# A change to a kernel

A Trainium2 kernel in raw Bass. Each change is traced through the code before it is run; then its result is given, and at the end why.

## The inputs

From the reference program:

~~~python
D_MODEL = 1024
BATCH = 1
SEQ = 512
DEPTH = 2
MIX_WIDTH = D_MODEL
MLA_HEADS = 8
MLA_NOPE_DIM = 64
MLA_ROPE_DIM = 32
MLA_V_DIM = 64
MLA_Q_LORA = 384
MLA_KV_LORA = 256
MLA_WIDTH = MLA_HEADS * MLA_V_DIM
ROPE_THETA = 10000.0
Q_BLOCK = 128
CONV_CH = MIX_WIDTH - MLA_WIDTH
CONV_GROUPS = 8
CONV_K = 31
IN_COLS = MLA_Q_LORA + MLA_KV_LORA + MLA_ROPE_DIM + 2 * CONV_CH
D_FF = 2816
FFN_CONV_K = 3
EPS = 1e-6
N_MIXERS = 2
N_SSD_LAYERS = (DEPTH + 1) // 2
N_HGRN_LAYERS = DEPTH // 2
SSD_EXPAND = 2
SSD_D_INNER = SSD_EXPAND * D_MODEL
SSD_HEAD_DIM = 64
SSD_N_HEADS = SSD_D_INNER // SSD_HEAD_DIM
SSD_N_GROUPS = 4
SSD_HEADS_PER_GROUP = SSD_N_HEADS // SSD_N_GROUPS
SSD_D_STATE = 128
SSD_CONV_WIDTH = 4
SSD_CHUNK = 128
SSD_BC_DIM = SSD_N_GROUPS * SSD_D_STATE
SSD_CONV_DIM = SSD_D_INNER + 2 * SSD_BC_DIM
SSD_IN_DIM = SSD_D_INNER + SSD_CONV_DIM + SSD_N_HEADS
HGRN_EXPAND = 128
HGRN_N_HEADS = D_MODEL // HGRN_EXPAND
HGRN_HEAD_V = D_MODEL // HGRN_N_HEADS
def setup_inputs(seed=0):
    out = dict(first_inputs(seed))
    for name, value in second_inputs(seed + 1).items():
        if name != "x":
            out[name + "_2"] = value
    return out
def setup_inputs(seed=0):
    import zlib
    import numpy as np
    out = dict(_drawn_inputs(seed))
    spreads = {}
    factors = {'g_mix': 8.0,
     'g_q': 8.0,
     'g_kv': 8.0,
     'b_dw_conv': 4.575,
     'g_conv_ln': 8.0,
     'b_conv_ln': 8.0,
     'g_ffn': 4.776,
     'b_dw_ffn': 4.981,
     'g_final': 2.945,
     'ssd_conv_b_2': 6.57,
     'ssd_d_2': 8.0,
     'ssd_norm_w_2': 8.0,
     'hgrn_norm_w_2': 8.0}
    for name, (base, spread) in spreads.items():
        noise = np.random.default_rng([zlib.crc32(name.encode()), seed]).standard_normal(out[name].shape)
        drawn = base * np.exp(spread * noise) if base else spread * noise
        out[name] = __import__('jax').numpy.asarray(drawn.astype(out[name].dtype))
    for name, factor in factors.items():
        out[name] = (out[name] * factor).astype(out[name].dtype)
    return out
~~~

## The kernel

This version passes the check below. Parts that the changes do not touch are left out, as marked.

~~~python
import math
from contextlib import ExitStack
import numpy as np
import concourse.bass as bass
from concourse import mybir
F32 = mybir.dt.float32
F32R = mybir.dt.float32r
I32 = mybir.dt.int32
U8 = mybir.dt.uint8
ALU = mybir.AluOpType
ACT = mybir.ActivationFunctionType
AX = mybir.AxisListType.X
P = 128
S = 512
TT = S // P
D = 1024
KD = D // P
DEPTH = 2
HEADS, NOPE, ROPE, VDIM = 8, 64, 32, 64
QK = NOPE + ROPE
Q_LORA, KV_LORA = 384, 256
KQ, KKV = Q_LORA // P, KV_LORA // P
CONV_CH, CONV_K = 512, 31
CT = CONV_CH // P
CPAD = CONV_K // 2
D_FF = 2816
FT = D_FF // P
# ... lines 28 to 32 left out
GN = 0
PL = GN + 8 * (DEPTH + 1)
L_GQ, L_GKV = 0, KQ
L_CW = L_GKV + KKV
L_CB = L_CW + CT * CONV_K
L_LG = L_CB + CT
L_LB = L_LG + CT
L_GF = L_LB + CT
L_FW = L_GF + KD
L_FB = L_FW + 2 * FT * 3
LPC = L_FB + 2 * FT
C_INVF = PL + DEPTH * LPC
C_PH, C_SG = C_INVF + 1, C_INVF + 2
ALPHA = (2.0 * DEPTH) ** 0.25
EPS2 = 1e-5
GROUPS, SH, HD, STATE, SCONV = 4, 32, 64, 128, 4
GH = SH // GROUPS
DI = SH * HD
# ... lines 51 to 59 left out
C_DTB = C_SG + 1
# ... lines 61 to 71 left out
T_KV, T_Q, T_KR = 4, 6, 9
W_O_ORDER = [(0, 0), (0, 2), (0, 4), (1, 0), (1, 2), (1, 4), (0, 6), (1, 6)]
W_O_BANK = [1, 2, 3, 4, 0, 5, 1, 2]
VW = VDIM + 1
# ... lines 76 to 82 stand in the diff
LBLK = W_IN + W_KV + W_UQ + W_O + W_UP + W_DN
O_KV = W_IN
# ... lines 85 to 92 left out
B_DT = 0
# ... lines 94 to 104 left out
A_Q = A_K + HEADS // 2
A_WO = A_Q + HEADS
A_UP = A_WO + KD
A_DN = A_UP + 2 * FT
A_ALL = A_DN + KD
X_DT = DEPTH * A_ALL
# ... lines 111 to 134 left out
def program(nc, xT, wts, prm_d, pos_d, ident_d, tri_d, lev_d, pT, out):
    es = ExitStack()
    with es:
# ... lines 138 to 140 left out
        def at(name, shape, dt=F32, off=None):
            size = int(np.prod(shape[1:])) * mybir.dt.size(dt)
            if off is None:
                off = top[0]
                top[0] += (size + 31) // 32 * 32
            return nc.alloc_sbuf_tensor_at(name, shape, dt, offset=off), off
        w_raw, _ = at("w_raw", [P, R, BLK])
        w_hi, _ = at("w_hi", [P, R, BLK], F32R)
        w_lo, _ = at("w_lo", [P, R, BLK], F32R)
        xres, _ = at("xres", [P, KD, S])
        x_hi, o_xhi = at("x_hi", [P, KD, S], F32R)
        x_lo, o_xlo = at("x_lo", [P, KD, S], F32R)
        ident, _ = at("ident", [P, P])
        ones, _ = at("ones", [P, P])
        rope_cs, o_rope = at("rope_cs", [P, S])
        rstd, _ = at("rstd", [P, S])
        root, o_root = at("root", [P, S])
        ssum, o_ssum = at("ssum", [P, S])
        sq, o_sq = at("sq", [P, 2, S])
        ones_r, o_onr = at("ones_r", [P, P], F32R)
# ... lines 161 to 168 stand in the diff
        rowm, _ = at("rowm", [P, 2, TT], F32, o_lbt)
        ecol, _ = at("ecol", [P, 2, 1], F32, o_lbt + 32)
        ebias, _ = at("ebias", [P, 2, 1], F32, o_lbt + 64)
        top[0] = (top[0] + 127) // 128 * 128
        big = top[0]
        v_sb, _ = at("v_sb", [P, TT, HEADS, VW], F32, o_xhi)
        o_sb, _ = at("o_sb", [P, 2, TT, P], F32, o_xhi + TT * HEADS * VW * 4)
        p_t, _ = at("p_t", [P, 2, TT, S], F32, o_xlo)
        k_hi, _ = at("k_hi", [P, HEADS, S], F32R)
        k_lo, _ = at("k_lo", [P, HEADS, S], F32R)
        upad, o_up = at("upad", [P, CT, S + 2 * CPAD])
        top[0] = (top[0] + 127) // 128 * 128
        yconv, o_yc = at("yconv", [P, CT, S])
        u_hi, o_uhi = at("u_hi", [P, CT, S], F32R)
        u_lo, _ = at("u_lo", [P, CT, S], F32R)
        kvf, _ = at("kvf", [P, KKV, S], F32, o_uhi)
        cqf, _ = at("cqf", [P, KQ, S], F32, o_uhi + 2 * 2048)
        cq_hi, o_cq = at("cq_hi", [P, KQ, S], F32R)
        raw_a, _ = at("raw_a", [P, KD + 3, S], F32R, o_cq)
        raw_b, _ = at("raw_b", [P, KD - 3, S], F32R, o_up)
        raw_hi = [raw_a[:, m, :] for m in range(KD)]
        raw_lo = [raw_a[:, KD + m, :] if m < 3 else raw_b[:, m - 3, :] for m in range(KD)]
        cq_lo, _ = at("cq_lo", [P, KQ, S], F32R)
        kv_hi, _ = at("kv_hi", [P, KKV, S], F32R)
        kv_lo, _ = at("kv_lo", [P, KKV, S], F32R)
        mrow, _ = at("mrow", [P, 2, S], F32R, o_uhi)
        ptmp, _ = at("ptmp", [P, 2, S], F32, o_uhi + 10240)
        q_hi, o_qhi = at("q_hi", [P, 2, S], F32R)
        q_lo, _ = at("q_lo", [P, 2, S], F32R)
        a_sb, _ = at("a_sb", [P, S], F32, o_qhi)
        g_sb, _ = at("g_sb", [P, S], F32, o_qhi + 2048)
        sg_sb, _ = at("sg_sb", [P, S], F32, o_qhi + 4096)
        qf, _ = at("qf", [P, S])
        wtmp, _ = at("wtmp", [P, S], F32, o_yc + 3 * 2048)
        krlo, _ = at("krlo", [P, S], F32R, o_qhi + 6144)
        mixer_end = top[0]
        top[0] = big
        f_hi, _ = at("f_hi", [P, FT, S], F32R)
        f_lo, _ = at("f_lo", [P, FT, S], F32R)
        xn, _ = at("xn", [P, 2, S])
        yz0, _ = at("yz0", [P, 2, S], F32, o_sq)
        yz1, _ = at("yz1", [P, 1, S])
        yz2, _ = at("yz2", [P, 1, S], F32, o_ssum)
        yz = [(yz0[:, 0, :], yz0[:, 1, :]), (yz1[:, 0, :], yz2[:, 0, :])]
        sgz, _ = at("sgz", [P, S], F32, o_root)
# ... lines 214 to 217 left out
        xdt, _ = at("xdt", [P, TT, GT * P])
        wx, _ = at("wx", [P, TT - 1, GT * P])
        hst, _ = at("hst", [P, TT - 1, GT * P])
        bT, _ = at("bT", [P, S])
        cT, _ = at("cT", [P, 2, S])
        b_l, _ = at("b_l", [P, TT - 1, P])
        cb, _ = at("cb", [P, S])
        seg, _ = at("seg", [P, 2, S])
        ctu, _ = at("ctu", [P, 2, S - P])
        cs, _ = at("cs", [P, S])
        cs_hi, _ = at("cs_hi", [P, S], F32R)
        cs_lo, _ = at("cs_lo", [P, S], F32R)
        csT, _ = at("csT", [P, TT, SH])
        dtT, _ = at("dtT", [P, TT, SH])
        w_t, _ = at("w_t", [P, TT, SH])
        dec, _ = at("dec", [P, TT, SH])
        cend, _ = at("cend", [P, TT, SH], F32, o_y + 4 * 2048)
        ident_r, _ = at("ident_r", [P, SH], F32R)
        aex, _ = at("aex", [P, 1])
        tri, _ = at("tri", [P, P], F32, o_onr)
        ssd_end = top[0]
        dtw = [at(f"dtw{i}", [P, S], F32, o_y + (8 + i) * 2048)[0] for i in range(8)]
        y2_hi, _ = at("y2_hi", [P, 8, S], F32R, o_work)
        y2_lo, _ = at("y2_lo", [P, 8, S], F32R, o_work + 16384)
        top[0] = big
        a_hi, _ = at("a_hi", [P, HF, S], F32R)
        a_lo, _ = at("a_lo", [P, HF, S], F32R)
        rl, _ = at("rl", [P, 2, S])
        sqf, _ = at("sqf", [P, 2, S])
        pf, _ = at("pf", [P, KP, S])
        p_hi, _ = at("p_hi", [P, KP, S], F32R)
        p_lo, _ = at("p_lo", [P, KP, S], F32R)
        sgp, _ = at("sgp", [P, 2, S])
        mlp_end = top[0]
        top[0] = big
        xg_hi, _ = at("xg_hi", [P, KD, S], F32R)
        xg_lo, _ = at("xg_lo", [P, KD, S], F32R)
        o_hi, o_lo = x_hi, x_lo
        qT, _ = at("qT", [P, S])
        sk, _ = at("sk", [P, S])
        kw, _ = at("kw", [P, 2, S])
        qw, _ = at("qw", [P, 2, S])
        fch, _ = at("fch", [P, 2, 2 * S])
        vT, _ = at("vT", [P, S])
        vt, _ = at("vt", [P, TT, P])
        sgh, _ = at("sgh", [P, 2, S])
        dg, _ = at("dg", [P, TT, P])
        offd, _ = at("offd", [P, 2, 384])
        osq, _ = at("osq", [P, S])
        ov, _ = at("ov", [P, S])
        rn, _ = at("rn", [P, S])
        lev, _ = at("lev", [P, DIAG, P], I32)
# ... lines 270 to 272 left out
        ps = [es.enter_context(nc.psum_tensor(f"ps{i}", [P, S], F32)) for i in range(8)]
# ... lines 274 to 278 left out
        acc_ready = sem("acc_ready")
        acc_free = [sem(f"acc_free{i}") for i in range(4)]
        x_new = sem("x_new")
        x_round = sem("x_round")
        x_split = sem("x_split")
        x_sq = sem("x_sq")
        sq_used = sem("sq_used")
        sum_ready = sem("sum_ready")
# ... lines 287 to 294 left out
        raw_scaled = sem("raw_scaled")
# ... lines 296 to 300 left out
        tap = sem("tap")
        u1_ready, ptap, pconv_done = sem("u1_ready"), sem("ptap"), sem("pconv_done")
        yc_ready, ln_ready, raw_passed, u_round, u_split = (sem("yc_ready"), sem("ln_ready"),
                                                                 sem("raw_passed"), sem("u_round"), sem("u_split"))
        xn_ready, y0_ready, side, yg_ready, sgz_ready = (sem("xn_ready"), sem("y0_ready"), sem("side"), sem("yg_ready"),
# ... lines 306 to 309 left out
        small_dve, small_act, csT_done = sem("small_dve"), sem("small_act"), sem("csT_done")
# ... lines 311 to 336 left out
        def _(sp):
# ... lines 338 to 355 left out
            for m in range(KD):
                sp.wait_ge(out_ready, m + 1)
                sp.dma_start(x_out[:, m, :], xres[:, m, :]).then_inc(s_out, 16)
            sp.wait_ge(s_out, KD * 16)
        @block.gpsimd
        def _(pool):
            def split(n):
# ... lines 363 to 366 left out
                nc.gpsimd.tensor_scalar(w_hi[:, s, :], w_raw[:, s, :], 1.0, 0.0, ALU.mult, ALU.add).then_inc(w_rounded[s], 1)
                pool.wait_ge(w_rounded[s], i + 1)
# ... lines 369 to 375 stand in the diff
                    if k == 0:
                        pool.wait_ge(u1_ready, l + 1)
                        ins = nc.gpsimd.tensor_scalar(y1, upad[:, c, k:k + S], w, prm[:, pc + L_CB + c, :], ALU.mult, ALU.add)
                    else:
                        if k >= 3:
                            pool.wait_ge(ptap, done + 2 * k - 2)
                        ins = nc.gpsimd.tensor_scalar(ptmp[:, k % 2, :], upad[:, c, k:k + S], w, None, ALU.mult)
                    ins.then_inc(ptap, 1)
# ... lines 384 to 398 stand in the diff
                for n in range(LBLK):
                    if l == 0 and n == 2:
                        pool.wait_ge(x_split, KD)
                    if n == O_UP + 2:
                        pool.wait_ge(x_split, l * 3 * KD + 2 * KD)
                    split(l * LBLK + n)
# ... lines 405 to 410 stand in the diff
            def block_in(n):
# ... lines 412 to 424 left out
            def bank(b, base):
                pe.wait_ge(acc_free[b], base + uses[b])
                uses[b] += 1
            def stat(out, l, k):
                pe.wait_ge(sum_ready, l * 6 + (k + 1))
                nc.tensor.matmul(out, ones[:, :], ssum[:, :], start=True, stop=True).then_inc(stat_ready, 1)
            def row_stat(out, l, k, extra=None):
                pe.wait_ge(sum_ready, l * 6 + (k + 1))
# ... lines 433 to 449 left out
            with pe.Fori(0, DEPTH) as l:
                lb = l * (LBLK // R)
                entered = {}
                for t, kt in IN_STEPS:
# ... lines 454 to 458 left out
                    if t < 2:
                        pe.wait_ge(x_split, l * 3 * KD + (kt + 1))
# ... lines 461 to 467 left out
                    if kt < KD - 1:
                        continue
                    mm.then_inc(acc_ready, 1)
                    passed.append(s)
                    if t == 7:
                        pe.wait_ge(rstd_ready, l + 1)
# ... lines 474 to 483 stand in the diff
                for i, b in enumerate(K_BANK):
                    if b < 4:
                        bank(b, l * BU[b] + 1)
                    for kt, s in ((0, s0), (1, s1)):
                        mm = three(ps[b][:, :], w_hi[:, s, i * P:(i + 1) * P], w_lo[:, s, i * P:(i + 1) * P],
                                   kv_hi[:, kt, :], kv_lo[:, kt, :], kt == 0, kt == KKV - 1)
                    mm.then_inc(acc_ready, 1)
                def query(h):
# ... lines 492 to 497 left out
                    mm.then_inc(acc_ready, 1)
                    if h % 2:
                        passed.append(s)
                def values(tt):
                    if tt == 1:
                        pe.wait_ge(acc_free[3], l * BU[3] + 1 + uses[3])
# ... lines 504 to 589 left out
                def mixed(n, ms, kts):
                    half, m0 = W_O_ORDER[n]
                    for m in ms:
                        b = W_O_BANK[m]
                        if half == 0 and kts[0] == 0 and b < 4:
                            bank(b, l * BU[b] + 1)
                        for kt in kts:
                            if half == 0:
                                pe.wait_ge(o_split, l * 4 + (kt + 1))
                            elif m == 0:
                                pe.wait_ge(u_split, l * CT + (kt + 1))
                            c = ((m - m0) * 4 + kt) * P
                            yh, yl = (u_hi[:, kt, :], u_lo[:, kt, :]) if half else (k_hi[:, 2 * kt, :], k_lo[:, 2 * kt, :])
                            mm = three(ps[b][:, :], w_hi[:, wo[n], c:c + P], w_lo[:, wo[n], c:c + P], yh, yl,
                                       half == 0 and kt == 0, half == 1 and kt == 3)
                        if half:
                            mm.then_inc(acc_ready, 1)
# ... lines 607 to 616 left out
                        stat(ps[6][:, :], l, 3)
                wo[0] = block_in((lb, O_WO))
# ... lines 619 to 626 stand in the diff
                wo[1] = block_in((lb, O_WO + 1))
                mixed(1, [2, 3], [0, 1, 2])
                mixed(0, [0, 1], [3])
                passed.append(wo[0])
                mixed(1, [2, 3], [3])
# ... lines 632 to 637 left out
                for j in range(4):
                    bank(j, l * BU[j] + 1)
                    s = block_in((lb, O_UP + j))
                    for kt in range(KD):
                        if j == 0:
# ... lines 643 to 649 stand in the diff
                    mm.then_inc(acc_ready, 1)
                    passed.append(s)
                with pe.Fori(1, FT // 2) as i:
                    for j in range(4):
                        pe.wait_ge(acc_free[j], l * BU[j] + i + uses[j])
                        s = block_in((lb + i, O_UP + j))
                        for kt in range(KD):
                            if j == 0:
                                pe.wait_ge(x_split, l * 3 * KD + (2 * KD + kt + 1))
                            mm = three(ps[j][:, :], w_hi[:, s, kt * P:(kt + 1) * P], w_lo[:, s, kt * P:(kt + 1) * P],
                                       x_hi[:, kt, :], x_lo[:, kt, :], kt == 0, kt == KD - 1)
                        mm.then_inc(acc_ready, 1)
# ... lines 662 to 767 left out
            def norm_sum(g):
                out = misc("sum", g)
                pe.wait_ge(gsum_ready, g + 1)
                nc.tensor.matmul(out[:, :], ones[:, :], ssum[:, :], start=True, stop=True).then_inc(misc_done, 1)
            first = []
            for j in range(3):
                bank2(j)
                first.append(block_in((Q0, B_DT + j)))
            for kt in range(KD):
# ... lines 777 to 783 stand in the diff
                               x_hi[:, kt, :], x_lo[:, kt, :], kt == 0, kt == KD - 1)
                    if kt == KD - 1:
                        mm.then_inc(acc_ready, 1)
# ... lines 787 to 791 left out
            pe.wait_ge(small_dve, 3)
# ... lines 793 to 796 left out
            nc.tensor.matmul(ps[3][:, 0:TT * SH], ones[0:SH, :], cend[0:SH, :, :], start=True, stop=True).then_inc(csT_done, 1)
            steps_of(ahead, KD)
            pe.wait_ge(small_act, 6)
            pe.wait_ge(small_dve, 6)
# ... lines 801 to 1006 left out
        def _(act):
# ... lines 1008 to 1014 stand in the diff
            NSQ = KKV + KQ + CT + 2 * KD
            act.wait_ge(s_prm, 32)
            act.wait_ge(s_x, 16)
            for m in range(4):
                rounded(m, prm[:, GN + m, :])
            for m in range(2):
                nc.scalar.activation(sq[:, m, :], xres[:, m, :], ACT.Square).then_inc(x_sq, 1)
# ... lines 1022 to 1029 left out
            with act.Fori(0, DEPTH) as l:
                lq = l * NSQ + KD
                lr = l * 5
                pc = l * LPC + PL
# ... lines 1034 to 1059 left out
                act.wait_ge(kvn_ready, l * KKV + KKV)
# ... lines 1061 to 1067 left out
                act.wait_ge(cqn_ready, l * KQ + KQ)
                for i in range(KQ):
                    nc.scalar.activation(cq_hi[:, i, :], cqf[:, i, :], ACT.Copy).then_inc(cq_round, 1)
                act.wait_ge(krlo_ready, l + 1)
                for i in range(2):
                    nc.scalar.activation(k_lo[64:128, 4 * i:4 * i + 4, :],
                                         krlo[64:128, :].bitcast(F32).unsqueeze(1).to_broadcast([64, 4, S]),
# ... lines 1075 to 1081 stand in the diff
                    nc.scalar.activation(k_hi[0:64, h, :], ps[K_BANK[h // 2]][r0:r0 + 64, :], ACT.Copy).then_inc(k_round, 1)
                def query_round(h):
# ... lines 1084 to 1093 left out
                                                   scale=ident[0:TT, qt:qt + 1])
                    ins.then_inc(shift_ready, 1)
# ... lines 1096 to 1101 stand in the diff
                    values(tt)
                shift(0)
                query_round(1)
                for h in range(HEADS):
                    if h >= 2:
                        act.wait_ge(pv_done, l * HEADS + (h - 1))
                    for kt in range(TT):
                        act.wait_ge(sc_ready, l * 36 + (TT + 4 * h + kt + 1))
                        nc.scalar.activation(p_t[:, h % 2, kt, :], ps[3 + kt % 2][:, :], ACT.Exp).then_inc(exp_done, 1)
# ... lines 1111 to 1113 left out
                            nc.scalar.activation(k_hi[:, 2 * p, :], ps[0][:, :], ACT.Copy).then_inc(o_round, 1)
                    if h + 1 < HEADS:
# ... lines 1116 to 1124 stand in the diff
                nc.scalar.activation(k_hi[:, HEADS - 2, :], ps[0][:, :], ACT.Copy).then_inc(o_round, 1)
                for c in range(CT):
                    act.wait_ge(ln_ready, l * CT + (c + 1))
                    nc.scalar.activation(yconv[:, c, :], yconv[:, c, :], ACT.Silu,
                                         bias=prm[:, pc + (L_LB + c), :])
                    act.drain()
                    nc.scalar.activation(u_hi[:, c, :], yconv[:, c, :], ACT.Copy).then_inc(u_round, 1)
                table(ACT.Sqrt)
                for m in range(KD):
                    act.wait_ge(x_new, l * 2 * KD + (m + 1))
                    nc.scalar.activation(raw_hi[m], xres[:, m, :], ACT.Identity, bias=0.0,
                                         scale=prm[:, pc + (L_GF + m), :]).then_inc(x_round, 1)
# ... lines 1137 to 1139 left out
                def up_in(i):
                    for z in range(2):
                        if i < 2:
                            act.wait_ge(raw_scaled, l * 4 + (2 * i + z + 1))
                        else:
                            act.wait_ge(acc_ready, l * A_ALL + (A_UP + 2 * i + z + 1))
# ... lines 1146 to 1194 left out
            def center(g, c):
                b = tile_in((g, c))
                k = conv_col(g, c)
                AC.activation(conv_dst(g, c), ps[b][:, :], ACT.Identity, bias=prm[:, C_CB + k, :],
                              scale=prm[:, C_CW + SCONV * k + SCONV - 1, :]).then_inc(center_ready, 1)
# ... lines 1200 to 1202 left out
            def z_silu(g, i):
                b = tile_in((g, f"z{i}"))
                AC.activation(y[:, GT * g + i, :], ps[b][:, :], ACT.Silu).then_inc(sz_ready, 1)
                act.drain().then_inc(acc_free[b], 1)
            def decays(g, r):
# ... lines 1208 to 1214 left out
                AC.activation(ctu[:, r % 2, :], ps[3][:, P:], ACT.Exp).then_inc(csb_read, 1)
                act.wait_ge(csb_read, k + 1)
                AC.activation(seg[:, r % 2, :], seg[:, r % 2, :], ACT.Exp, scale=-1.0).then_inc(dec_ready, 1)
            def gated_square(g, p):
                act.wait_ge(yz_ready, GT * g + p + 1)
                if GT * g + p >= 2:
                    act.wait_ge(lsq_used, GT * g + p - 1)
                AC.activation(sq[:, p % 2, :], y[:, GT * g + p, :], ACT.Square).then_inc(lsq_ready, 1)
            def norm_root(g):
                n = MISC_AT[("sum", g, 0)]
# ... lines 1225 to 1234 stand in the diff
            center(0, "x0")
            conv_silu(0, "B")
            conv_silu(0, "C")
            center(0, "x1")
            act.wait_ge(small_dve, 3)
# ... lines 1240 to 1245 left out
            AC.activation(dec[:, :, :], ps[3][:, 0:TT * SH].rearrange("p (t h) -> p t h", t=TT), ACT.Exp).then_inc(small_act, 1)
            act.wait_ge(small_dve, 5)
            AC.activation(w_t[:, :, :], w_t[:, :, :], ACT.Exp).then_inc(small_act, 1)
            for g in range(GROUPS):
# ... lines 1250 to 1274 left out
                for r in range(GH):
# ... lines 1276 to 1285 left out
                    if r + 1 < GH:
                        decays(g, r + 1)
# ... lines 1288 to 1301 stand in the diff
                    act.wait_ge(xc_ready, k * KD + m + 1)
                    if k * KD + m >= 2:
                        act.wait_ge(lsq_used, DI // P + k * KD + m - 1)
                    AC.activation(sq[:, m % 2, :], xres[:, m, :], ACT.Square).then_inc(lsq_ready, 1)
                act.wait_ge(lnu_ready, k * (KD + 1) + 1)
                AC.activation(row[:, 3, :], row[:, 2, :], ACT.Sqrt, bias=eps2[:, :]).then_inc(root2_ready, 1)
                for m in range(KD):
                    act.wait_ge(lnu_ready, k * (KD + 1) + m + 2)
                    b = prm[:, C_LB + k * KD + m, :]
                    AC.activation(x_hi[:, m, :], xres[:, m, :], ACT.Identity, bias=b).then_inc(ln_ready2, 1)
# ... lines 1312 to 1315 left out
            def mlp(L):
                AC.dma_start(pf[:, :, :], pT[L].rearrange("(t p) s -> p t s", p=P)).then_inc(s_p, 16)
                for hf in range(2):
                    with act.Fori(0, HF // 4) as q:
                        for j in range(4):
                            n = (2 * L + hf) * HF + j
                            act.wait_ge(acc_ready, q * 4 + (X_ML[L] + hf * (HF + KD) + j + 1))
# ... lines 1323 to 1402 left out
        def _(dve):
            V = nc.vector
            def split_x(m, n, gain):
                dve.wait_ge(x_round, n + 1)
                V.scalar_tensor_tensor(x_lo[:, m, :], xres[:, m, :], gain, x_hi[:, m, :].bitcast(F32), ALU.mult,
                                       ALU.subtract).then_inc(x_split, 1)
            def add_square(i, last, n, sums, acc=ssum):
                dve.drain()
                dve.wait_ge(x_sq, n + 1)
                if i == 0:
                    if not (isinstance(sums, int) and sums == 0):
                        dve.wait_ge(stat_ready, sums)
                    ins = V.tensor_copy(acc[:, :], sq[:, i % 2, :])
                else:
                    ins = V.tensor_tensor(acc[:, :], acc[:, :], sq[:, i % 2, :], ALU.add)
                ins.then_inc(sq_used, 1)
                if last:
                    dve.drain().then_inc(sum_ready, 1)
            NSQ = KKV + KQ + CT + 2 * KD
# ... lines 1422 to 1467 left out
            for m in range(KD):
                dve.drain()
                dve.wait_ge(x_sq, m + 1)
                if m == 0:
                    V.tensor_copy(ps[7][:, :], sq[:, 0, :]).then_inc(sq_used, 1)
                else:
                    V.tensor_tensor(ps[7][:, :] if m < KD - 1 else root[:, :], ps[7][:, :], sq[:, m % 2, :],
                                    ALU.add).then_inc(sq_used, 1)
            dve.drain().then_inc(sum_ready, 1)
            dve.wait_ge(rope_ready, 1)
            V.tensor_scalar(rope_cs[r, :], rope_cs[r, :], prm[r, C_SG, :], None, ALU.mult)
            with dve.Fori(0, DEPTH) as l:
                la = l * A_ALL
                lq = l * NSQ + KD
                pc = l * LPC + PL
                def acc(i):
                    dve.wait_ge(acc_ready, la + (i + 1))
# ... lines 1485 to 1487 left out
                def evacuate(dst, t):
                    acc(A_IN + t)
# ... lines 1490 to 1502 stand in the diff
                        if k == 0:
                            ins = V.tensor_scalar(a, upad[:, c, k:k + S], w, prm[:, pc + (L_CB + c), :], ALU.mult, ALU.add)
                        elif k == 1:
                            ins = V.tensor_scalar(a, upad[:, c, k:k + S], w, None, ALU.mult)
                        elif k < CONV_K:
                            dve.wait_ge(tap, done - 1)
                            ins = V.scalar_tensor_tensor(a if k < CONV_K - 1 else yconv[:, c, :], upad[:, c, k:k + S], w, a,
                                                         ALU.mult, ALU.add)
                        else:
                            dve.wait_ge(tap, done)
                            ins = V.tensor_tensor(yconv[:, c, :], yconv[:, c, :], a, ALU.add)
                        ins.then_inc(tap, 1)
                        nstep[0] += 1
                def gated(c):
                    dve.wait_ge(sig_ready, l * CT + (c + 1))
# ... lines 1518 to 1619 left out
                def o_lo_part(p):
                    dve.wait_ge(o_round, l * 4 + (p + 1))
                    V.tensor_tensor(k_lo[:, 2 * p, :], ps[0][:, :], k_hi[:, 2 * p, :].bitcast(F32),
                                    ALU.subtract).then_inc(o_split, 1)
                    dve.drain().then_inc(acc_free[0], 1)
# ... lines 1625 to 1629 left out
                conv(1)
                query(1)
                conv(2)
                query_split(1)
# ... lines 1634 to 1641 stand in the diff
                        row_max(h + 1, qt)
                        conv(1 if h else 0)
                        if qt == 2 and h >= 3 and h % 2:
                            o_lo_part(h // 2 - 1)
                        if h == HEADS - 2 and qt == 2:
                            dve.drain()
                            V.tensor_tensor(ssum[:, :], ssum[:, :], yconv[:, 3, :], ALU.add)
                    conv(3)
                    if h:
# ... lines 1651 to 1656 stand in the diff
                        conv(2)
                        query_split(h + 2)
                def centred(c):
                    V.scalar_tensor_tensor(yconv[:, c, :], ps[6][:, :], -1.0 / CONV_CH, yconv[:, c, :], ALU.mult,
# ... lines 1661 to 1664 left out
                o_lo_part(HEADS // 2 - 2)
                o_part(HEADS - 2)
# ... lines 1667 to 1673 stand in the diff
                def scaled(c):
                    V.scalar_tensor_tensor(yconv[:, c, :], yconv[:, c, :], prm[:, pc + (L_LG + c), :], ps[7][:, :],
# ... lines 1676 to 1680 left out
                scaled(3)
                for c in range(CT):
# ... lines 1683 to 1703 stand in the diff
                    if m >= 2:
                        dve.wait_ge(x_split, l * 3 * KD + (2 * KD + m - 1))
                    V.scalar_tensor_tensor(xn[:, m % 2, :], xres[:, m, :], prm[:, pc + (L_GF + m), :], ps[4][:, :],
                                           ALU.mult, ALU.mult).then_inc(xn_ready, 1)
                def normal_split(m):
                    dve.wait_ge(x_round, l * 3 * KD + (2 * KD + m + 1))
                    V.tensor_tensor(x_lo[:, m, :], xn[:, m % 2, :], x_hi[:, m, :].bitcast(F32), ALU.subtract).then_inc(x_split, 1)
                def raw_factor(j):
                    acc(A_UP + j)
                    V.tensor_tensor(ps[j][:, :], ps[j][:, :], rstd[:, :], ALU.mult).then_inc(raw_scaled, 1)
# ... lines 1714 to 1754 left out
                def product_split(i):
                    dve.wait_ge(f_round, l * FT + (i + 1))
                    V.tensor_tensor(f_lo[:, i, :], yz[i % 2][1], f_hi[:, i, :].bitcast(F32), ALU.subtract).then_inc(f_split, 1)
# ... lines 1758 to 1766 left out
                for m in range(KD):
                    residual(m, m % 4, A_DN + m, l * 3 * KD + (3 * KD + m), prm[:, l * KD + (GN + KD + m), :],
                             lq + (KKV + KQ + CT + KD + m), l * 6 + 6, root)
            dve.wait_ge(root_ready, DEPTH * 5 + 1)
# ... lines 1771 to 1786 stand in the diff
                V.memset(lbt[:, 0, 0:1], 0.0).then_inc(a_split, 1)
# ... lines 1788 to 1793 stand in the diff
                return 16 + g if c == "B" else 20 + g if c == "C" else 4 * g + int(c[1])
            def conv_sides(g, c):
                n = 6 * g + CONV_T.index(c)
                b, col, d = TILE_AT[(g, c)] % 3, C_CW + SCONV * conv_col(g, c), conv_dst(g, c)
                dve.wait_ge(center_ready, n + 1)
                for back in range(1, SCONV):
                    ins = V.scalar_tensor_tensor(d[:, back:], ps[b][:, 0:S - back], prm[:, col + SCONV - 1 - back, :], d[:, back:],
                                                 ALU.mult, ALU.add)
                    if back < SCONV - 1:
# ... lines 1803 to 1821 stand in the diff
            dve.drain()
            V.tensor_tensor(w[3], w[3], w[4], ALU.add)
            conv_sides(0, "C")
            conv_sides(0, "x0")
# ... lines 1826 to 1858 left out
            def pair(g, p):
                n = GT * g + p
                dve.wait_ge(yh_done, GH * g + 2 * p + 2)
                dve.wait_ge(sz_ready, n + 1)
                V.scalar_tensor_tensor(xs[:, g % 2, p, :], xs[:, g % 2, p, :], prm[:, C_DS + n, :], ps[4 + p % 2][:, :],
                                       ALU.mult, ALU.add).then_inc(y_read, 1)
                dve.drain()
                V.tensor_tensor(y[:, n, :], xs[:, g % 2, p, :], y[:, n, :], ALU.mult).then_inc(yz_ready, 1)
            def add_squares(g, p):
                dve.wait_ge(lsq_ready, GT * g + p + 1)
                if p == 1:
                    V.tensor_tensor(ssum[:, :], sq[:, 0, :], sq[:, 1, :], ALU.add).then_inc(lsq_used, 1)
                    dve.drain().then_inc(lsq_used, 1)
                else:
                    V.tensor_tensor(ssum[:, :], ssum[:, :], sq[:, p % 2, :], ALU.add).then_inc(lsq_used, 1)
                    if p == GT - 1:
                        dve.drain().then_inc(gsum_ready, 1)
                    else:
                        dve.drain()
# ... lines 1878 to 1894 left out
            for g in range(GROUPS):
# ... lines 1896 to 1922 left out
                for r in range(GH):
                    if g + 1 < GROUPS and r >= 3:
                        conv_sides(g + 1, CONV_T[r - 3])
                    if r >= 2 and r % 2 == 0:
                        pair(g, r // 2 - 1)
                    if r + 1 < GH:
                        decayed(g, r + 1)
                    if r in (5, 7):
# ... lines 1931 to 1946 stand in the diff
                V.scalar_tensor_tensor(xres[:, m, :], xres[:, m, :], scale, ps[m % 4][:, :], ALU.mult, ALU.add)
                dve.drain().then_inc(acc_free[m % 4], 1)
            def add_centred(k, index, scale):
# ... lines 1950 to 1959 left out
                for m in range(H):
                    V.tensor_tensor(xres[:, m, :], xres[:, m, :], ps[4][:, :], ALU.subtract).then_inc(xc_ready, 1)
                dve.drain()
                def add_in(m):
# ... lines 1964 to 1966 left out
                    dve.wait_ge(lsq_ready, DI // P + k * KD + m + 1)
# ... lines 1968 to 2165 left out
    stream, prm = [], []
# ... lines 2167 to 2236 left out
    return np.ascontiguousarray(np.concatenate(stream)), np.ascontiguousarray(np.concatenate(prm, axis=1))
# ... lines 2238 to 2257 left out
    ins = {k: np.asarray(v) for k, v in inputs.items()}
    stream, prm = lay_out(ins)
# ... lines 2260 to 2275 left out
~~~

## The check

Each version is built for the chip and then run in the instruction-level simulator with its race detector on. The run must end, and the outputs must be finite and agree with the reference within bounds. A version can fail by a data race, a semaphore race, a deadlock, NaN or inf, wrong values, a read of memory that it has not written, or a refusal by the build. The simulator fills memory that was never written with NaN and refuses most reads of bytes that still belong to an earlier tile. The race detector takes semaphore waits and drains, with what follows from them, as order. Queue order serves between TensorE's matmuls and transposes, except in the row-tile case below; on another engine it does not order a compute instruction's write after an earlier compute instruction's read, whatever the distance. It also counts as data races, when nothing orders them, two engines on one PSUM bank and 32-partition quadrant, reads included; two matmuls from different row tiles of one tiling mode into one bank and quadrant; and two Pool instructions in which different Q7 cores both read or both write the same 16 partitions, the cores being counted from each operand's start partition. A wait on an engine's compute instruction covers its earlier compute instructions. Most reads of SBUF or PSUM bytes last written under another tensor's name are refused, padding included.

## Change 1, to the kernel above

~~~diff
--- before.py
+++ after.py
@@ -76,7 +76,8 @@
 K_BANK = [2, 3, 5, 1]
 POOL_CH = 2
 CONV_BY_DVE = [0, 1, 3]
-POOL_TAPS = {15: 3, 17: 4, 19: 24}
+POOL_K = 27
+POOL_TAPS = {16: 3, 17: 4, 19: 20}
 W_IN, W_KV, W_UQ, W_O, W_UP, W_DN = 14, 2, 4, 8, 2 * FT, 24
 IN_STEPS = ([(0, 0), (0, 1), (0, 2), (1, 0), (1, 1), (0, 3), (1, 2), (1, 3)]
             + [(t, kt) for kt in range(4, KD) for t in (0, 1)] + [(t, kt) for t in range(2, W_IN) for kt in range(KD)])
@@ -161,8 +162,9 @@
         prm, _ = at("prm", [P, NPRM, 1])
         negmax, _ = at("negmax", [P, 2, TT])
         rowinv, _ = at("rowinv", [P, TT])
-        consts, _ = at("consts", [P, 5])
-        epsc, turn, eps2, spare = consts[:, 0:1], consts[:, 1:2], consts[:, 2:3], consts[:, 4:5]
+        consts, _ = at("consts", [P, 8])
+        epsc, turn, eps2 = consts[:, 0:1], consts[:, 1:2], consts[:, 2:3]
+        spare = {ACT.Sqrt: consts[:, 4:5], ACT.Silu: consts[:, 5:6], ACT.Exp: consts[:, 6:7]}
         half_mean, _ = at("half_mean", [P, P], F32, o_rope)
         row, _ = at("row", [P, 6, TT], F32, o_rope + 512)
         lbt, o_lbt = at("lbt", [P, 3, HH])
@@ -369,7 +371,7 @@
                 nc.gpsimd.tensor_tensor(w_lo[:, s, :], w_raw[:, s, :], w_hi[:, s, :].bitcast(F32),
                                         ALU.subtract).then_inc(w_split[s], 1)
             def conv_steps(l):
-                c, pc, done = POOL_CH, l * LPC + PL, l * (2 * CONV_K - 2)
+                c, pc, done = POOL_CH, l * LPC + PL, l * (2 * POOL_K - 2)
                 y1 = yconv[:, c, :]
                 def scaled(k):
                     w = prm[:, pc + L_CW + c * CONV_K + k, :]
@@ -384,15 +386,15 @@
                 def added(k):
                     pool.wait_ge(ptap, done + 2 * k)
                     nc.gpsimd.tensor_tensor(y1, y1, ptmp[:, k % 2, :],
-                                            ALU.add).then_inc(ptap if k < CONV_K - 1 else pconv_done, 1)
+                                            ALU.add).then_inc(ptap if k < POOL_K - 1 else pconv_done, 1)
                 scaled(0)
                 scaled(1)
                 yield
-                for k in range(2, CONV_K):
+                for k in range(2, POOL_K):
                     scaled(k)
                     added(k - 1)
                     yield
-                added(CONV_K - 1)
+                added(POOL_K - 1)
                 yield
             for l in range(DEPTH):
                 steps = conv_steps(l)
@@ -405,6 +407,8 @@
                     for _ in range(POOL_TAPS.get(n, 0)):
                         next(steps)
             for n in range(DEPTH * LBLK, NBLK):
+                if n == DEPTH * LBLK + B_DT + 4:
+                    pool.wait_ge(x_split, DEPTH * 3 * KD + 2 * KD)
                 split(n)
         @block.tensor
         def _(pe):
@@ -474,10 +478,10 @@
                         row_stat(ps[4], l, 1, 0)
                     if t == 8:
                         row_factor(ps[4], l * 5 + 1)
-                    if t == T_KR + 1:
+                    if t == T_KR:
                         pe.wait_ge(kvn_ready, l * KKV + KKV)
                         row_stat(ps[4], l, 2, 1)
-                    if t == T_KR + 2:
+                    if t == T_KR + 1:
                         row_factor(ps[4], l * 5 + 2)
                 s0, s1 = block_in((lb, O_KV)), block_in((lb, O_KV + 1))
                 pe.wait_ge(kv_split, l * KKV + KKV)
@@ -619,8 +623,8 @@
                 mixed(0, [0], [0, 1])
                 for qt in range(TT):
                     weighted(last, qt)
+                mixed(0, [0], [2])
                 row_stat(ps[7], l, 4)
-                mixed(0, [0], [2])
                 mixed(0, [1], [0, 1, 2])
                 row_factor(ps[7], l * 5 + 3)
                 turned(HEADS // 2 - 1)
@@ -643,7 +647,7 @@
                             pe.wait_ge(x_split, l * 3 * KD + (KD + kt + 1))
                         if j == 0 and kt == 6:
                             row_stat(ps[4], l, 5)
-                        if j == 1 and kt == 3:
+                        if j == 1 and kt == 2:
                             row_factor(ps[4], l * 5 + 4)
                         mm = three(ps[j][:, :], w_hi[:, s, kt * P:(kt + 1) * P], w_lo[:, s, kt * P:(kt + 1) * P],
                                    raw_hi[kt], raw_lo[kt], kt == 0, kt == KD - 1)
@@ -777,7 +781,7 @@
                 pe.wait_ge(x_split, DEPTH * 3 * KD + kt + 1)
                 if kt == 2:
                     row_stat(ps[4], DEPTH, 0)
-                if kt == 4:
+                if kt == 3:
                     row_factor(ps[4], DEPTH * 5)
                 for j, s in enumerate(first):
                     mm = three(ps[j][:, :], w_hi[:, s, kt * P:(kt + 1) * P], w_lo[:, s, kt * P:(kt + 1) * P],
@@ -1008,7 +1012,7 @@
             def rounded(m, gain):
                 nc.scalar.activation(x_hi[:, m, :], xres[:, m, :], ACT.Identity, bias=0.0, scale=gain).then_inc(x_round, 1)
             def table(func):
-                nc.scalar.activation(spare[:, :], epsc[:, :], func)
+                nc.scalar.activation(spare[func], epsc[:, :], func)
             def square(i, n, src):
                 act.wait_ge(sq_used, n if i == 0 else n - 1)
                 nc.scalar.activation(sq[:, i % 2, :], src, ACT.Square).then_inc(x_sq, 1)
@@ -1075,7 +1079,6 @@
                                          ACT.Copy).then_inc(kr_split, 1)
                 sigmoid(2)
                 sigmoid(3)
-                table(ACT.Exp)
                 for h in range(HEADS):
                     r0 = (h % 2) * 64
                     act.wait_ge(acc_ready, l * A_ALL + (A_K + h // 2 + 1))
@@ -1096,6 +1099,7 @@
                 def conv_square(c):
                     act.wait_ge(yc_ready, l * CT + (c + 1))
                     square(c, lq + (KKV + KQ + c), yconv[:, c, :])
+                table(ACT.Exp)
                 values(0)
                 query_round(0)
                 for tt in range(1, TT):
@@ -1116,9 +1120,9 @@
                         shift(h + 1)
                     if h + 2 < HEADS:
                         query_round(h + 2)
-                table(ACT.Sqrt)
                 for c in range(CT):
                     conv_square(c)
+                table(ACT.Sqrt)
                 sqrt(ps[7], 3, CONV_CH, epsc[:, :])
                 table(ACT.Silu)
                 act.wait_ge(ot_done, l * 4 + 4)
@@ -1225,10 +1229,10 @@
                 act.wait_ge(misc_done, n + 1)
                 AC.activation(root[:, :], ps[6 + n % 2][:, :], ACT.Sqrt, bias=eps2[:, :], scale=1.0 / (GT * P)).then_inc(root2_ready, 1)
                 act.drain().then_inc(misc_free[n % 2], 1)
+            center(0, "B")
             act.wait_ge(small_dve, 1)
             AC.activation(dtw[1][0:SH, :], dtw[1][0:SH, :], ACT.Exp).then_inc(small_act, 1)
             AC.activation(aex[0:SH, :], prm[0:SH, C_AL, :], ACT.Exp).then_inc(small_act, 1)
-            center(0, "B")
             center(0, "C")
             act.wait_ge(small_dve, 2)
             AC.activation(dtw[7][0:SH, :], dtw[2][0:SH, :], ACT.Ln).then_inc(small_act, 1)
@@ -1288,14 +1292,16 @@
                     if r >= 2 and r % 2 == 0:
                         gated_square(g, r // 2 - 1)
             z_silu(GROUPS - 1, 3)
-            gated_square(GROUPS - 1, 3)
             def y_round(k):
                 act.wait_ge(y_norm, k + 1)
                 AC.activation(x_hi[:, k, :] if k < 8 else y2_hi[:, k - 8, :], y[:, k, :], ACT.Copy).then_inc(y_hi_ready, 1)
-            for k in range(8):
+            for k in range(4):
+                y_round(k)
+            gated_square(GROUPS - 1, 3)
+            for k in range(4, 12):
                 y_round(k)
             norm_root(GROUPS - 1)
-            for k in range(8, DI // P):
+            for k in range(12, DI // P):
                 y_round(k)
             def layer_norm(k):
                 for m in range(KD):
@@ -1490,13 +1496,25 @@
                     return V.tensor_tensor(dst, ps[t % 4][:, :], rstd[:, :], ALU.mult)
                 nstep = [0]
                 PER = CONV_K + 1
+                STEPS = PER * len(CONV_BY_DVE) + CONV_K - POOL_K
                 def conv(n):
                     for _ in range(n):
                         i, k = divmod(nstep[0], PER)
+                        if nstep[0] == STEPS:
+                            return
+                        done = l * STEPS + nstep[0]
                         if i == len(CONV_BY_DVE):
-                            return
+                            dve.wait_ge(tap, done)
+                            a, u = ps[6][:, :], upad[:, POOL_CH, POOL_K + k:POOL_K + k + S]
+                            w = prm[:, pc + (L_CW + POOL_CH * CONV_K + POOL_K + k), :]
+                            if k == 0:
+                                ins = V.tensor_scalar(a, u, w, None, ALU.mult)
+                            else:
+                                ins = V.scalar_tensor_tensor(a, u, w, a, ALU.mult, ALU.add)
+                            ins.then_inc(tap, 1)
+                            nstep[0] += 1
+                            continue
                         c = CONV_BY_DVE[i]
-                        done = l * PER * len(CONV_BY_DVE) + nstep[0]
                         a, w = ps[6 + k % 2][:, :], prm[:, pc + (L_CW + c * CONV_K + k), :] if k < CONV_K else None
                         if k < 2 and i:
                             dve.wait_ge(tap, done - 1)
@@ -1634,8 +1652,8 @@
                 for h in range(HEADS - 1):
                     for qt in range(TT):
                         if h == HEADS - 2 and qt == 2:
-                            conv(PER * 3)
-                            assert nstep[0] == PER * len(CONV_BY_DVE)
+                            conv(STEPS)
+                            assert nstep[0] == STEPS
                             dve.drain()
                             dve.wait_ge(stat_ready, l * 6 + 3)
                             V.tensor_tensor(ssum[:, :], yconv[:, 0, :], yconv[:, 1, :], ALU.add)
@@ -1651,6 +1669,8 @@
                         o_part(h - 1)
                     if h == HEADS - 2:
                         dve.wait_ge(pconv_done, l + 1)
+                        V.tensor_tensor(yconv[:, POOL_CH, :], ps[6][:, :], yconv[:, POOL_CH, :], ALU.add)
+                        dve.drain()
                         V.tensor_tensor(ssum[:, :], ssum[:, :], yconv[:, POOL_CH, :], ALU.add).then_inc(sum_ready, 1)
                     if h + 2 < HEADS:
                         query(h + 2)
@@ -1667,7 +1687,14 @@
                 centred(2)
                 centred(3)
                 for c in range(CT):
-                    add_square(c, c == CT - 1, lq + (KKV + KQ + c), l * 6 + 4)
+                    dve.drain()
+                    dve.wait_ge(x_sq, lq + (KKV + KQ + c + 1))
+                    if c == 0:
+                        V.tensor_copy(ps[6][:, :], sq[:, 0, :]).then_inc(sq_used, 1)
+                    else:
+                        V.tensor_tensor(ps[6][:, :] if c < CT - 1 else ssum[:, :], ps[6][:, :], sq[:, c % 2, :],
+                                        ALU.add).then_inc(sq_used, 1)
+                dve.drain().then_inc(sum_ready, 1)
                 o_part(HEADS - 1)
                 inverse(3)
                 dve.wait_ge(factor_ready, l * 5 + 4)
@@ -1683,21 +1710,28 @@
                     dve.wait_ge(u_round, l * CT + (c + 1))
                     V.tensor_tensor(u_lo[:, c, :], yconv[:, c, :], u_hi[:, c, :].bitcast(F32),
                                     ALU.subtract).then_inc(u_split, 1)
-                def residual(m, b, index, n, gain, sqn, sums, total=ssum, raw=False):
+                def residual(m, b, index, n, gain, sqn, sums, total=ssum):
                     acc(index)
                     ins = V.tensor_tensor(xres[:, m, :], ps[b][:, :], xres[:, m, :], ALU.add)
                     ins.then_inc(x_new, 1)
                     if b < 4:
                         dve.drain().then_inc(acc_free[b], 1)
-                    if raw:
-                        dve.wait_ge(x_round, n + 1)
-                        V.scalar_tensor_tensor(raw_lo[m], xres[:, m, :], gain, raw_hi[m].bitcast(F32), ALU.mult,
-                                               ALU.subtract).then_inc(x_split, 1)
-                    else:
-                        split_x(m, n, gain)
+                    split_x(m, n, gain)
                     add_square(m, m == KD - 1, sqn, sums, total)
+                def mixed_in(m):
+                    b = W_O_BANK[m]
+                    acc(A_WO + m)
+                    V.tensor_tensor(xres[:, m, :], ps[b][:, :], xres[:, m, :], ALU.add).then_inc(x_new, 1)
+                    if b < 4:
+                        dve.drain().then_inc(acc_free[b], 1)
+                mixed_in(0)
                 for m in range(KD):
-                    residual(m, W_O_BANK[m], A_WO + m, l * 3 * KD + (KD + m), prm[:, pc + (L_GF + m), :], lq + (KKV + KQ + CT + m), l * 6 + 5, raw=True)
+                    if m + 1 < KD:
+                        mixed_in(m + 1)
+                    dve.wait_ge(x_round, l * 3 * KD + (KD + m + 1))
+                    V.scalar_tensor_tensor(raw_lo[m], xres[:, m, :], prm[:, pc + (L_GF + m), :], raw_hi[m].bitcast(F32),
+                                           ALU.mult, ALU.subtract).then_inc(x_split, 1)
+                    add_square(m, m == KD - 1, lq + (KKV + KQ + CT + m), l * 6 + 5)
                 inverse(4)
                 dve.wait_ge(factor_ready, l * 5 + 5)
                 def normal(m):
@@ -1771,16 +1805,16 @@
             V.reciprocal(rowm[:, 1, :], rowm[:, 0, :]).then_inc(root_used, 1)
             dve.wait_ge(factor_ready, DEPTH * 5 + 1)
             V.tensor_copy(rstd[:, :], ps[4][:, :])
-            for m in range(KD + 1):
-                if m < KD:
-                    V.scalar_tensor_tensor(xres[:, m, :], xres[:, m, :], prm[:, GN + 2 * KD + m, :], ps[4][:, :], ALU.mult,
-                                           ALU.mult).then_inc(xn_ready, 1)
-                if m:
-                    dve.wait_ge(x_round, (DEPTH * 3 + 1) * KD + m)
-                    V.tensor_tensor(x_lo[:, m - 1, :], xres[:, m - 1, :], x_hi[:, m - 1, :].bitcast(F32),
-                                    ALU.subtract).then_inc(x_split, 1)
-            dve.drain()
             w = [t[0:SH, :] for t in dtw]
+            def normal_last(m):
+                V.scalar_tensor_tensor(xres[:, m, :], xres[:, m, :], prm[:, GN + 2 * KD + m, :], ps[4][:, :], ALU.mult,
+                                       ALU.mult).then_inc(xn_ready, 1)
+            def normal_low(m):
+                dve.wait_ge(x_round, (DEPTH * 3 + 1) * KD + m + 1)
+                V.tensor_tensor(x_lo[:, m, :], xres[:, m, :], x_hi[:, m, :].bitcast(F32), ALU.subtract).then_inc(x_split, 1)
+            def raw_factor_last(n):
+                dve.wait_ge(acc_ready, X_DT + n + 1)
+                V.tensor_tensor(ps[n][:, :], ps[n][:, :], rstd[:, :], ALU.mult).then_inc(raw_scaled, 1)
             V.memset(eps2[:, :], EPS2)
             V.memset(half_mean[:, :], 2.0 / D)
             for _ in range(2):
@@ -1788,6 +1822,20 @@
                 dve.drain()
             V.memset(cs[:, :], 0.0)
             V.tensor_copy(ident_r[:, :], ident[:, 0:SH])
+            normal_last(0)
+            for m in range(1, KD - 1):
+                normal_last(m)
+                normal_low(m - 1)
+            dve.wait_ge(acc_ready, X_DT + 1)
+            V.tensor_tensor(w[0], ps[0][0:SH, :], rstd[0:SH, :], ALU.mult).then_inc(acc_free[0], 1)
+            normal_last(KD - 1)
+            normal_low(KD - 2)
+            V.tensor_scalar(w[0], w[0], prm[0:SH, C_DTB, :], None, ALU.add)
+            raw_factor_last(1)
+            V.scalar_tensor_tensor(w[1], w[0], -1.0, w[0], ALU.mult, ALU.min).then_inc(small_dve, 1)
+            normal_low(KD - 1)
+            raw_factor_last(2)
+            dve.drain()
             def conv_dst(g, c):
                 return bT[:, :] if c == "B" else cT[:, g % 2, :] if c == "C" else xs[:, g % 2, int(c[1]), :]
             def conv_col(g, c):
@@ -1803,19 +1851,10 @@
                         dve.drain()
                 ins.then_inc(conv_taps, 1)
                 dve.drain().then_inc(acc_free[b], 1)
-            dve.wait_ge(acc_ready, X_DT + 1)
-            V.tensor_tensor(w[0], ps[0][0:SH, :], rstd[0:SH, :], ALU.mult).then_inc(acc_free[0], 1)
-            dve.drain()
-            V.tensor_scalar(w[0], w[0], prm[0:SH, C_DTB, :], None, ALU.add)
-            dve.drain()
-            V.scalar_tensor_tensor(w[1], w[0], -1.0, w[0], ALU.mult, ALU.min).then_inc(small_dve, 1)
-            for n in (1, 2):
-                dve.wait_ge(acc_ready, X_DT + n + 1)
-                V.tensor_tensor(ps[n][:, :], ps[n][:, :], rstd[:, :], ALU.mult).then_inc(raw_scaled, 1)
-            dve.drain()
+            conv_sides(0, "B")
             dve.wait_ge(small_act, 2)
             V.tensor_scalar(w[2], w[1], 1.0, None, ALU.add).then_inc(small_dve, 1)
-            conv_sides(0, "B")
+            dve.drain()
             V.tensor_scalar(w[3], w[2], 1.0, None, ALU.subtract)
             dve.drain()
             V.tensor_scalar(w[4], w[3], 0.0, None, ALU.is_equal)
@@ -1931,16 +1970,20 @@
                         add_squares(g, (r - 3) // 2)
                     if r == 1 and g:
                         group_norm(g - 1)
-            pair(GROUPS - 1, 3)
-            add_squares(GROUPS - 1, 3)
             def y_lo_part(k):
                 dve.wait_ge(y_hi_ready, k + 1)
                 hi, lo = (x_hi[:, k, :], x_lo[:, k, :]) if k < 8 else (y2_hi[:, k - 8, :], y2_lo[:, k - 8, :])
                 V.tensor_tensor(lo, y[:, k, :], hi.bitcast(F32), ALU.subtract).then_inc(y_split, 1)
-            for k in range(8):
+            y_lo_part(0)
+            y_lo_part(1)
+            pair(GROUPS - 1, 3)
+            y_lo_part(2)
+            y_lo_part(3)
+            add_squares(GROUPS - 1, 3)
+            for k in range(4, 12):
                 y_lo_part(k)
             group_norm(GROUPS - 1)
-            for k in range(8, DI // P):
+            for k in range(12, DI // P):
                 y_lo_part(k)
             def add_to(m, index, scale):
                 dve.wait_ge(acc_ready, index + m + 1)
~~~

### Trace

1. The hunks, in diff order:
- Constants: `POOL_K = 27`, `POOL_TAPS = {16: 3, 17: 4, 19: 20}`.
- `consts` grows to `[P, 8]`; `spare` becomes three columns keyed by function.
- Pool: `ptap` base, loop bounds, `pconv_done`; a new wait on `x_split` before split `B_DT + 4`.
- PE: `row_stat`/`row_factor` move earlier in the input tiles; `mixed(0, [0], [2])` moves before `row_stat(ps[7])`; two factors move one kt earlier.
- ACT: `table` calls move; `center(0, "B")` moves ahead of the `small_dve` wait; `y_round` is regrouped around `gated_square(3,3)`.
- DVE: four tail taps of channel 2 go into `ps[6]`; the tail is added to `yconv[2]`; conv squares accumulate in `ps[6]`; `mixed_in` replaces the raw residual; the final normalisation is interleaved with `w[0]`, `w[1]`; `y_lo_part` is regrouped.

2. Pool counts. `scaled(0)` and `scaled(1)` give 2 on `ptap`; k = 2..26 gives 25 pairs, total 52, which is 2·27−2. `added(26)` waits for `done + 52` and increments `pconv_done`. A middle trip, k = 10, waits for 18 in `scaled` and `added(9)` waits for 18; both are reached. Yields are 1+25+1 = 27, and the dictionary sums to 3+4+20 = 27. The generator is neither exhausted nor left short.

3. `consts` was 20 bytes rounded to 32 and is now 32, so nothing moves. Columns 4, 5 and 6 are distinct from `eps2` at 2. The printed calls use Sqrt, Silu and Exp only, all present as keys. Any call in omitted lines is not visible.

4. DVE tail taps. `STEPS` = 32·3 + 4 = 100. Steps 96..99 give i = 3, k = 0..3 and read `upad[:, 2, 27+k : 27+k+512]`, whose last column is 30+512 = 542, exactly the row width. Each waits for `tap >= l*100 + nstep`, so every earlier tap has finished, including step 94's read of `ps[6]`. Layer 1 starts at 100, matching the 100 increments of layer 0. Pool covers taps 0..26 and DVE 27..30: none is doubled or lost.

5. Could `ps[6]` be overwritten before the tail is added? `conv(STEPS)` is followed by a drain, then `pconv_done` is awaited, `yconv[2]` is updated, drained and summed before `sum_ready`. `stat(ps[6], l, 3)` waits for that `sum_ready`, so PE cannot enter bank 6 by that call first. Closed.

6. The squares in `ps[6]`. `centred(3)` reads bank 6, then the first iteration drains before `tensor_copy(ps[6])`. Each later add drains first. The last writes `ssum`; was stat 3 still reading it? `centred` consumes stat 3's result, so that matmul is finished. `sq_used` gets 4, `x_sq` indices equal the old n+1, `sum_ready` gets 1. VectorE takes one PSUM input per instruction here, as the Trainium skill's PSUM page requires; the output is fp32.

7. PE moves. At t = 9 PE has already incremented `acc_ready` for tile 9, so kv tiles 4, 5, q tiles 6..8 and kr are available. Does DVE wait for tile 10 before `kvn_ready` or `sum_ready` 3? Those lines are left out; no printed line makes a cycle. `mixed(0,[0],[2])` needs `o_split` 3; `o_lo_part(2)` stands before the centred squares on DVE, so it precedes the sum that `row_stat` needs.

8. `mixed_in`. m = 0 is added before the loop; trip 0 adds m = 1, then waits `x_round` for m = 0. ACT produces that after `x_new`, so the read of `xres[0]` is ordered. Trip 6 adds m = 7, whose bank 2 was freed by `mixed_in(1)`. Trip 7 adds nothing. `x_new` and `x_split` still get 8 each. PE's m = 6, 7 need only frees from m = 0, 1. No cycle.

9. Final normalisation. PE's first blocks wait `DEPTH*3*KD + kt + 1`, met by the residual splits (8 initial plus 24 per layer). So waiting `X_DT + 1` before the last normal split does not deadlock. Low splits: 0..5 in the loop, then 6, 7. Total is DEPTH·24 + 16, exactly the Pool's new wait; DVE needs only B_DT blocks 0..2 to get there, and Pool has split 0..3. `lbt` aliases `rowm`: the reciprocal's read is covered by `factor_ready`, which follows `root_used`.

10. The removed drains around `w[0]`. Writer: `V.tensor_tensor(w[0], ps[0]...)`. Then `normal_last(7)`, `normal_low(6)`, then `V.tensor_scalar(w[0], w[0], ...)`. `normal_low(6)` waits on the round of m = 6, whose `xn_ready` predates the writer, so that chain does not cover it. The second pair has `raw_factor_last(1)` between it and the `w[1]` computation. These are read-after-write (and write-after-write), not a write after an earlier read. The Trainium skill's VectorE page says one intervening DVE op removes the measured stale read; here there are two, then one. The check's stated distance-independent objection concerns write after read, which does not occur on `w[0]`. This closes on that rule, with some doubt over the detector. The adjacent `w[2]` to `w[3]` pair got its own drain.

11. First SSD tiles. `center(0,"B")` needs bank 1's scale, from `raw_factor_last(1)`, which needs of ACT only work issued before that center, such as the round of m = 6 that `normal_low(6)` waits for. `conv_sides(0,"B")` needs that center, then DVE waits `small_act` 2, which needs only `small_dve` 1, already given. No circle.

12. Ending. `y_round(0..3)` follows `z_silu(3,3)`, as did the old rounds, and uses norms of group 0. DVE waits for `y_hi_ready` 2 before `pair(3,3)`; ACT needs nothing of that pair for those. `y_round(8..11)` writes `y2_hi` over work buffers: `gated_square(3,3)` waits `yz_ready` 16, after `yh_done` for the last head, so PE's reads and DVE's `xs` read are finished. Each k in 0..15 occurs once on both engines.

13. Weighing. The riskiest new access is the undrained `w[0]` chain, closed by the intervening DVE instructions under the skill's measured rule. Next is the early `kvn_ready` wait, with omitted consumers. No certain fault follows from the printed lines, so a pass is the likelier result, a data race the main alternative.

Verdict before the run: it passes the check (chance of passing: 69 in 100).

### Result

The version failed with a data race.

~~~text
RaceCondition: Single-core race (core 0)
READ(dtw0_129) without proper synchronization with prior op WRITE(dtw0_129) which is DVE instruction #945, but this READ is only synchronized with DVE instructions through #943.
Prior Instruction I-17844 : DVE TensorTensor wait:S[acc_ready]>=173 out=[dt.float32@dtw0_129_set:[[512, 32], [1, 512]]] in=[dt.float32@ps0_set:[[512, 32], [1, 512]], dt.float32@rstd_58_set:[[512, 32], [1, 512]]] op=AluOpType.mult  update:S[acc_free0]++1
Current Instruction I-17848 : DVE TensorScalarPtr out=[dt.float32@dtw0_129_set:[[512, 32], [1, 512]]] in=[dt.float32@dtw0_129_set:[[512, 32], [1, 512]], dt.float32@prm_63_set+677:[[904, 32], [1, 1]]] op0=AluOpType.add reverse0=False op1=AluOpType.bypass reverse1=False apply_transpose=False is_tensor_scalar_addr=False is_scalar_tensor_tensor=False is_tensor_tensor_scan=False negate_second_output=False 
~~~

## Trying a fix

DVE instruction #945 writes `w[0]` after waiting for `acc_ready` 173, and the `tensor_scalar` on `w[0]` reads it while ordered only through #943. Step 10 saw this pair but closed it on intervening DVE instructions, which the detector does not take as order. The preceding loop ends with `normal_last(6)`, then `normal_low(5)`, so these are #943 and #944. After the write, `normal_low(6)` waits for ACT's round of m = 6, which follows #943 only. The change removed the drain there. It also removed the one between the `tensor_scalar` and the `w[1]` instruction, where `raw_factor_last(1)` waits only for a PE matmul. Both reads need completion order on DVE. A drain directly before each supplies it and keeps the interleaving.

~~~diff
--- before.py
+++ after.py
@@ -1831,6 +1831,8 @@
             normal_last(KD - 1)
             normal_low(KD - 2)
+            dve.drain()
             V.tensor_scalar(w[0], w[0], prm[0:SH, C_DTB, :], None, ALU.add)
             raw_factor_last(1)
+            dve.drain()
             V.scalar_tensor_tensor(w[1], w[0], -1.0, w[0], ALU.mult, ALU.min).then_inc(small_dve, 1)
             normal_low(KD - 1)
~~~

The first drain completes #945 before `w[0]` is read and rewritten; the second completes that rewrite before `w[1]` is computed. Neither changes a semaphore count or a buffer, and a DVE drain waits only for DVE work already issued, so no new circle arises. The later `w[2]` to `w[3]` pair has its drain. What remains is a fault after this point that the stop hid, chiefly in the regrouped ending with its `y2_hi` and `y2_lo` writes, where some lines are left out. Chance of passing: 85 in 100.

The patched version passed the check.

The pass confirms that the two drains clear the reported race and that no other fault was hidden behind it; the patched version was not run on a chip. The patch cures the fault and keeps the interleaving, giving up only DVE overlap at two points. The second drain was not tested alone. The bias instruction, with the second drain and the `w[1]` instruction behind it, could instead stand without the first drain after `normal_low(KD - 1)`, whose `x_round` wait follows the `xn_ready` of `normal_last(KD - 1)`, issued after the `w[0]` write.

## Why change 1 failed

The deciding rule comes from the check: between compute instructions only waits and drains, with what follows from them, give order, and queue order serves only between TensorE's matmuls and transposes, except in the row-tile case. It holds for a DVE read after a DVE write too. Before the change, a `dve.drain()` stood directly after each of the two `w[0]` writes.

On a chip, the Trainium skill's VectorE page measured that one intervening DVE op removes the stale read. Two and one stand here, so by that measurement only the checker objects (not run on a chip).

The trace in hindsight. Step 10 went wrong, and only in its closing. It found both undrained pairs and correctly showed that the wait in `normal_low(6)` does not reach the writer. It then closed them because "the check's stated distance-independent objection concerns write after read". That clause adds a case; it does not excuse a read after a write.

The skill's one-intervening-op measurement describes silicon and was used as though the checker accepted it. The printed diff showed the answer: the removed block had a `dve.drain()` after each `w[0]` write, and the new block has its first drain only after `raw_factor_last(2)`.

Step 13 carried this closing into the forecast. A small slip in step 4: 542 is the exclusive end of the tap slice, so its last column is 541. The counts on `ptap`, `tap` and `x_split` hold when recounted, and the patched version passed with them unchanged.

To carry over. When a change replaces a drain between a VectorE write and a VectorE read of the same tile with other VectorE work, trace up to which VectorE instruction the remaining waits and drains actually reach. If it is earlier than the writer, this check reports a race, even where the VectorE page's measurement finds the distance enough on silicon.
